# A change to a kernel

A Trainium2 kernel in raw Bass. Each change is traced through the code before it is run; then its result is given, and at the end why.

## The inputs

From the reference program:

~~~python
D_MODEL = 1024
BATCH = 1
SEQ = 512
DEPTH = 2
CHUNK = 64
Q_BLOCK = 128
HEAD_DIM = 64
N_HEADS_DIFF = 4
DIFF_V_DIM = 2 * HEAD_DIM
N_HEADS_SB = 8
N_HEADS_FOX = 8
W_DIFF = N_HEADS_DIFF * DIFF_V_DIM
W_SB = N_HEADS_SB * HEAD_DIM
W_FOX = N_HEADS_FOX * HEAD_DIM
D_MIX = W_DIFF + W_SB + W_FOX
ROT_DIM = HEAD_DIM // 4
ROPE_THETA = 500000.0
NORM_EPS = 1e-6
IN_SPLITS = [W_DIFF, W_DIFF, W_DIFF, W_DIFF,
             W_SB, W_SB, W_SB, W_SB,
             W_FOX, W_FOX, W_FOX, W_FOX,
             N_HEADS_FOX]
D_IN = sum(IN_SPLITS)
GRID_W = 64
CTX_LEN = 256
N_MIXERS = 4
EPS = 1e-6
NEG_INF = -1e30
F32 = jnp.float32
HY_ORDER = 2
HY_SHORT = 3
HY_EMB = 33
HY_FFN = 64
HY_FAST_DECAY = 0.3
HY_SLOW_DECAY = 1.5
HY_TARGET = 1e-2
HY_SHIFT = 0.05
SW_HQ = 16
SW_HKV = 4
SW_REP = SW_HQ // SW_HKV
SW_HD = 64
SW_WINDOW = 128
SW_BLOCK = SW_WINDOW
ROPE_BASE = 10000.0
GD_H = 8
GD_DK = 128
GD_DV = 128
GD_QK = GD_H * GD_DK
GD_V = GD_H * GD_DV
GD_CONV = 3
GD_CHUNK = 64
def setup_inputs(seed=0):
    out = dict(first_inputs(seed))
    for name, value in second_inputs(seed + 1).items():
        if name != "x":
            out[name + "_2"] = value
    return out
def setup_inputs(seed=0):
    import zlib
    import numpy as np
    out = dict(_drawn_inputs(seed))
    spreads = {}
    factors = {'diff_subln': 3.566,
     'ctx_2': 4.753,
     'ada_b_2': 3.944,
     'norm1_w_2': 8.0,
     'norm2_w_2': 39.707,
     'final_norm_w_2': 8.675,
     'hy_b_in_2': 7.938,
     'hy_short_b_2': 7.566,
     'hy_ffn_b1_2': 5.915,
     'hy_ffn_b2_2': 4.331,
     'hy_sin_freq_2': 8.0,
     'hy_b_out_2': 64.0,
     'sw_sink_2': 8.0}
    for name, (base, spread) in spreads.items():
        noise = np.random.default_rng([zlib.crc32(name.encode()), seed]).standard_normal(out[name].shape)
        drawn = base * np.exp(spread * noise) if base else spread * noise
        out[name] = jnp.asarray(drawn.astype(out[name].dtype))
    for name, factor in factors.items():
        out[name] = (out[name] * factor).astype(out[name].dtype)
    return out
~~~

## The kernel

This version passes the check below. Parts that the changes do not touch are left out, as marked.

~~~python
from contextlib import ExitStack
import math
import numpy as np
import concourse.bass as bass
from concourse import mybir
F32 = mybir.dt.float32
BF16 = mybir.dt.bfloat16
U32 = mybir.dt.uint32
ALU = mybir.AluOpType
ACT = mybir.ActivationFunctionType
AX_X = mybir.AxisListType.X
P = 128
D = 1024
KD = D // P
T = 512
TC = 256
DEPTH = 2
# ... lines 18 to 27 left out
WCH = 2048
# ... lines 29 to 42 left out
def shape_constants():
    c = {}
    c["ident"] = np.eye(P, dtype=np.float32)
    i, j = np.arange(P)[:, None], np.arange(P)[None, :]
    m = lambda ok: np.where(ok, 0.0, NEG).astype(np.float32)
    c["masks"] = np.concatenate([m(j // 64 <= i // 64), m(j < i), m(j <= i), m(j >= i)], axis=1)
    inv = np.float32(500000.0) ** (-np.arange(0, 16, 2, dtype=np.float32) / np.float32(16))
    ang = (np.arange(T, dtype=np.float32)[:, None] * inv[None, :]).astype(np.float32)
    cos, sin = np.cos(ang).T, np.sin(ang).T
    rc, rs = np.ones((64, T), np.float32), np.zeros((64, T), np.float32)
    rc[0:8], rc[32:40], rs[0:8], rs[32:40] = cos, cos, -sin, sin
    two = lambda a: np.concatenate([a, a], axis=0)
    c["rope"] = np.concatenate([two(rc), two(rs)], axis=1)
    row = np.repeat(np.arange(T // 64, dtype=np.float32), 64)
    col = np.tile(np.arange(64, dtype=np.float32), T // 64)
    inv = np.float32(10000.0) ** (-np.arange(16, dtype=np.float32) / np.float32(16))
    ang = np.concatenate([row[:, None] * inv, col[:, None] * inv], axis=-1).astype(np.float32)
    cos, sin = np.cos(ang).T, np.sin(ang).T
    c["axial"] = np.concatenate([two(np.concatenate([cos, cos])), two(np.concatenate([-sin, sin]))], axis=1).astype(np.float32)
    tiled = lambda a: a.reshape(-1, P, a.shape[1]).transpose(1, 0, 2).reshape(P, -1)
    for n, L in (("l", T), ("c", TC)):
        half = L // 2
        even, odd, t, s = 2 * np.arange(half), 2 * np.arange(half) + 1, np.arange(half), np.arange(half + 1)
        turn = lambda f, x: 2 * np.pi * ((x[:, None] * f[None, :]) % (4 * L)) / (4 * L)
        fwd = [np.cos(turn(even, 2 * t + 1)), np.cos(turn(odd, 2 * t + 1)),
               np.sin(turn(even, 2 * t + 1)), np.sin(turn(odd, 2 * t + 1))]
        fwd[2][:, 0] = np.where(t % 2, -1.0, 1.0)
# ... lines 70 to 76 stand in the diff
        packed[0, behind] = 1.0
        c[f"inv_{n}"] = packed.astype(np.float32)
        tt = np.linspace(0.0, 1.0, L, dtype=np.float32)[:, None]
        w = (np.float32(2.0 * math.pi) * np.arange(L, dtype=np.float32)[:, None] / np.float32(L)).astype(np.float32)
        fr = np.linspace(1e-4, 15, 16, dtype=np.float32)[None, :]
        fw_ = (fr * w).astype(np.float32)
        z = np.concatenate([tt, np.cos(fw_), -np.sin(fw_)], axis=-1)
        c[f"pos_{n}"] = np.ascontiguousarray(z.T).astype(np.float32)
# ... lines 85 to 91 stand in the diff
    c["token"] = np.repeat(number, 2, axis=1)
    return c
class Map:
    def __init__(self, at=0):
        self.at = at
    def take(self, n):
        a = self.at
        self.at += n
        return a
# ... lines 101 to 108 left out
class Engine:
    def __init__(self, e, name, sems):
        self.e, self.name, self.sems = e, name, sems
        self.counts = {}
        self.last = None
        sems.phase = 0
    def mark(self, sem=None):
        sem = sem or f"{self.name}_step"
        self.counts[sem] = self.counts.get(sem, 0) + 1
        self.last = (self.sems[sem], self.counts[sem])
        return self.sems[sem]
# ... lines 120 to 127 left out
    A.counts = {}
    A.last = None
def clear_last_phase(A):
    A.e.wait_ge(A.sems["arrived"], 3 * (A.sems.phase + 1))
    numbers = [sem.num for sem in A.sems.sets[A.sems.phase % 2].values()]
# ... lines 133 to 145 left out
def build(nc, a, out):
    with ExitStack() as ctx:
        S = Sems()
# ... lines 149 to 172 left out
        AR_ = total.at
        AR_END = 57040
        M = ctx.enter_context(nc.sbuf_tensor("mem", [P, AR_END], F32))
        ps = ctx.enter_context(nc.psum_tensor("ps", [P, 8, 512], F32))
        def v(at, *dims, p=P, p0=0):
            n = int(np.prod(dims))
            x = M[p0:p0 + p, at:at + n]
            if len(dims) == 2:
                x = x.rearrange("p (a b) -> p a b", b=dims[1])
            if len(dims) == 3:
                x = x.rearrange("p (a b c) -> p a b c", b=dims[1], c=dims[2])
            return x
# ... lines 185 to 196 left out
        MISC = v(MISC_, 96)
# ... lines 198 to 212 left out
        mm = nc.tensor.matmul
        tr = nc.tensor.transpose
        act = nc.scalar.activation
        tt, ts, stt = nc.vector.tensor_tensor, nc.vector.tensor_scalar, nc.vector.scalar_tensor_tensor
        class Stream:
            def __init__(self, e):
                self.e, self.n = e, 0
            def load(self, src):
# ... lines 221 to 223 left out
                if self.n in (DEPTH * N_HYB + 4, DEPTH * N_HYB + 5):
                    self.e.wait_ge(S["mod_used"], DEPTH * MOD_SLOTS)
# ... lines 226 to 248 left out
        H_PHASES = 3
# ... lines 250 to 313 left out
        def act_norm(A, src, sq, rs, n, bank, turn, loads=(), summed=False):
# ... lines 315 to 335 left out
        def pe_spread(A, rs, n, banks, at=0):
# ... lines 337 to 345 left out
        def pe_norm(A, sq, rs, n, bank, turn, banks=None):
# ... lines 347 to 380 left out
        SMALL = MISC[:, 32:96]
# ... lines 382 to 431 left out
        def pool_hyb_proj(A, l):
            gp = nc.gpsimd.tensor_tensor
            def made(out, x, y, op, sem):
                if A.last:
                    A.e.wait_ge(*A.last)
                gp(out, x, y, op).then_inc(A.mark(sem), 1)
# ... lines 438 to 509 left out
            def add(out, unit, x, sem="product_read"):
                A.e.wait_ge(S["product"], PRODUCT_NO[unit])
                tt(out, seven(l, unit), x, ALU.add).then_inc(A.mark(sem), 1)
# ... lines 513 to 770 left out
        def pe_attn(A):
            for s in range(len(UN) + LAG):
# ... lines 773 to 788 left out
                if s >= LAG:
# ... lines 790 to 795 left out
                    lo = 512 - (i + 1) * P if kind == 1 else 0
# ... lines 797 to 850 left out
        def dve_attn(A):
# ... lines 852 to 855 left out
                    nc.vector.tensor_copy(QT[:, pair, :], ps[:, 6 + hh % 2, :]).then_inc(A.mark("o_out"), 1)
# ... lines 857 to 862 left out
            for s in range(len(UN) + LAG + 1):
# ... lines 864 to 871 left out
                if 1 <= s <= len(UN):
# ... lines 873 to 877 left out
                    inv = SMALL[:, 40 + 2 * (u % 4):42 + 2 * (u % 4)]
# ... lines 879 to 887 left out
                    else:
                        p0, p1 = pset[:, 0, 0:kw], pset[:, 1, 0:kw]
                        nc.vector.reciprocal(inv, sums).then_inc(A.mark(), 1)
                        A.e.wait_ge(*A.last)
                        if kind == 0:
                            tt(inv[:, 1:2], inv[:, 1:2], SMALL[:, 5:6], ALU.mult).then_inc(A.mark(), 1)
                            A.e.wait_ge(*A.last)
                            ts(p1, p1, inv[:, 1:2], None, ALU.mult).then_inc(A.mark(), 1)
                            A.e.wait_ge(*A.last)
                            stt(p0, p0, inv[:, 0:1], p1, ALU.mult, ALU.add).then_inc(A.mark("weights"), 1)
                        else:
                            ts(p0, p0, inv[:, 0:1], None, ALU.mult).then_inc(A.mark(), 1)
                            ts(p1, p1, inv[:, 1:2], None, ALU.mult).then_inc(A.mark("weights"), 1)
# ... lines 901 to 905 left out
        def pe_hyb_out(A, st, l):
# ... lines 907 to 941 left out
            for k in range(KD):
                A.e.wait_ge(S["squares"], 4 + KD + k + 1)
                m = pe_sums(7, SQ[:, k, :], k == 0, k == KD - 1)
                if l + 1 < DEPTH:
                    A.e.wait_ge(S["f_ready"], k + 1)
# ... lines 947 to 962 left out
        def act_hyb_out(A, l):
# ... lines 964 to 976 left out
            for k in range(KD):
                A.e.wait_ge(S["b_ready"], k + 1)
                act(SQ[:, k, :], XT[:, k, :], ACT.Square).then_inc(A.mark("squares"), 1)
                if l + 1 < DEPTH:
                    gain = LS_ + (l + 1) * N_LV + LAYER_COLS["g_pre"][0] + k
                    act(EARLY[:, k, :], XT[:, k, :], ACT.Copy, scale=M[:, gain:gain + 1]).then_inc(A.mark("f_ready"), 1)
# ... lines 983 to 985 left out
        def dve_hyb_out(A):
# ... lines 987 to 989 left out
            for h in range(4):
                q = blocks(QT[:, h, :])
                stt(q, q, SMALL[:, 8:9], spread(HEAD_BANKS, h * P), ALU.mult, ALU.mult).then_inc(A.mark(), 1)
# ... lines 993 to 1010 left out
        def act_mod_norm(A, n, sq, rs, layer, which, turn, bank=7, loads=(), summed=False):
            L, X, H = side(n)
# ... lines 1013 to 1016 left out
        def dve_mod_norm(A, n, sq, rs, layer, which, norm, turn, banks, summed=False):
            L, X, H = side(n)
            sc = v(MOD_ + layer * 96, 48, 2)[:, (which + 1) * KD:(which + 2) * KD, n]
            g = MISC[:, 40:48]
            if not summed:
                dve_squares(A, X, sq)
            stt(g, sc, 1.0, gv(norm, layer * KD, KD), ALU.add, ALU.mult).then_inc(A.mark(), 1)
            dve_invert(A, rs, turn)
            A.e.wait_ge(S["spread"], turn)
            for k in range(KD):
                stt(blocks(H[:, k, :]), blocks(X[:, k, :]), g[:, k:k + 1], spread(banks), ALU.mult, ALU.mult)\
# ... lines 1028 to 1036 stand in the diff
        HEP, HEM, HOM, HOP = 2, 3, 1, 0
        FILTER_OF = (HEP, HEM, HOM, HOP)
        DATA_OF = (0, 1, 1, 0)
        class Hy:
            def __init__(s, n):
                s.n = n
                s.L = L = (T, TC)[n]
                s.H = L // 2
                s.tag = "lc"[n]
                s.norm_banks = ((2, 3, 4, 5), (2, 3))[n]
# ... lines 1047 to 1053 stand in the diff
                s.H2, s.HR = v(H2_, L + 1), v(HR_, L + 1)
                other = (HT_, HT_ + 2048)[n]
# ... lines 1056 to 1062 stand in the diff
        HYENAS = [Hy(0), Hy(1)]
        CX_HE = [v(at, 4, 512) for at in (HE_, HE_ + 2048)]
        CX_FOLD = v(INV_ + 516, 8, TC // 2).rearrange("p (a b) t -> p a b t", a=2)
        OUT_TMP = [v(U3_ + 10240 + 512 * i, 512) for i in range(4)]
        W3_AT, FB_AT = (W3_, FWD_ + 512), (FB_, FWD_ + 1024)
        OUT_BIAS, OUT_BIAS_C = MISC[:, 48:56], MISC[:, 24:32]
        def window_slot(e, y, n, j):
            at = DEPTH * N_HYB + sum(HY_SLOTS[:y.n]) + 12 + n * y.ne + j
            e.wait_ge(S[f"w_in{PLACE[at]}"], LANDED[at])
            return v(SLOT_AT[PLACE[at]], 4, 512)
        def load_filter_out(e, sem, n, at=0):
            c, o = UNITS[n]
            for d in range(2):
                lo = o * 2048 + d * 1024 + c * 512
                e.dma_start(v(W3_AT[at], 512, p=64, p0=64 * d), a["hy_ffn_w3_2"][:, lo:lo + 512]).then_inc(sem, 16)
# ... lines 1078 to 1086 stand in the diff
            w = window_slot(A.e, y, n, j)
            for m in range(4):
                A.e.wait_ge(S["filter_full"], done + m + 1)
                tt(y.HE[:, m, j, :], ps[:, bank + m, :], w[:, m, :], ALU.mult).then_inc(A.mark("filter_used"), 1)
# ... lines 1091 to 1116 stand in the diff
            for r in range(2):
                A.e.wait_ge(S["b_ready"], r + 1)
                act(v(H2_, L, p=(64, P)[r]), v(y.Q_, L, p=(64, P)[r]), ACT.Sin).then_inc(A.mark("c_ready"), 1)
            for j in range(24):
                A.e.wait_ge(S["psum_full"], j + 1)
                if j >= 2:
# ... lines 1123 to 1126 left out
                if j == 3:
                    A.e.wait_ge(S["e_ready"], 2)
# ... lines 1129 to 1134 left out
        def pe_hy_a(A, y, st):
            L = y.L
            if y.n:
                pe_norm(A, v(KS_, KD, L), v(y.Q_, L), L, 7, 1, y.norm_banks)
            else:
                A.e.wait_ge(S["inverted"], 1)
                pe_spread(A, v(y.Q_, L), L, y.norm_banks)
            _, _, H = side(y.n)
            for j in range(24):
# ... lines 1144 to 1155 left out
                if j == 0:
                    A.e.wait_ge(S["const_in"], 16 * 5)
                    mm(ps[0:64, 6, 0:L], v(FB_, 64, p=33), v(HR_, L, p=33), start=True, stop=True).then_inc(A.mark("e_ready"), 1)
                if j == 1:
                    A.e.wait_ge(S["c_ready"], 1)
                    mm(ps[:, 5, 0:L], v(FB_ + 64, P, p=64), v(H2_, L, p=64), start=True, stop=True).then_inc(A.mark("e_ready"), 1)
                for t in range(y.ne):
                    if j == FILTER_AT[t]:
# ... lines 1164 to 1166 left out
                        for m in range(4):
                            if t:
                                A.e.wait_ge(S["filter_used"], m + 1)
# ... lines 1170 to 1180 left out
        def dve_hy_a(A, y):
# ... lines 1182 to 1186 left out
            for r in range(2):
                A.e.wait_ge(S["e_ready"], r + 1)
# ... lines 1189 to 1197 left out
                stt(x, n, -PI2_HI, x, ALU.mult, ALU.add).then_inc(A.mark(), 1)
                A.e.wait_ge(*A.last)
                stt(x, n, -PI2_LO, x, ALU.mult, ALU.add).then_inc(A.mark(), 1)
                A.e.wait_ge(*A.last)
                ts(x, x, PI_IN, -PI_IN, ALU.min, ALU.max).then_inc(A.mark("b_ready"), 1)
                A.e.wait_ge(S["c_ready"], r + 1)
            nc.vector.memset(y.H2[:, L:L + 1], 0.0).then_inc(A.mark(), 1)
            A.e.wait_ge(*A.last)
            nc.vector.tensor_copy(y.HR, y.H2[:, ::-1]).then_inc(A.mark("i_ready"), 1)
# ... lines 1207 to 1211 left out
            for j in range(24):
                u, o = y.UT[j % 2], y.U3[:, j, :]
                A.e.wait_ge(S["act_out"], j + 1)
                ts(o, u[:, 1:L + 1], gv("hy_sw", 24 + j), gv("hy_sb", j), ALU.mult, ALU.add).then_inc(A.mark(), 1)
                A.e.wait_ge(*A.last)
                stt(o, u[:, 0:L], gv("hy_sw", j), o, ALU.mult, ALU.add).then_inc(A.mark(), 1)
                A.e.wait_ge(*A.last)
                stt(o, u[:, 2:L + 2], gv("hy_sw", 48 + j), o, ALU.mult, ALU.add).then_inc(A.mark("dve_out"), 1)
                for t in range(y.ne):
                    if j == FILTER_AT[t] + 1:
# ... lines 1222 to 1233 stand in the diff
                    A.e.wait_ge(S["turned_out"], 2 * ne * n)
                for i in range(4 * ne):
# ... lines 1236 to 1244 stand in the diff
                for j in range(ne):
                    for m in range(4):
                        if j:
                            A.e.wait_ge(S["filter_used"], 4 * (ne * (n - 1) + j - 1) + m + 1)
                        else:
                            A.e.wait_ge(S["act_out"], 4 * ne * n - 3 + m)
                        pe_filter(A, y, j, m, m)
            def turn(n):
                A.e.wait_ge(S["data_folded"], n + 1)
                for j in range(2 * ne):
                    A.e.wait_ge(S["filter_used" if n < LAST else "act_out"], 4 * ne * (n + 1) - 3 + j)
                    for b in range(4):
                        m = tr(ps[:, j, b * P:(b + 1) * P], y.FOLD[:, j // ne, b, j % ne * P:(j % ne + 1) * P], IDENT)
                    m.then_inc(A.mark("turned"), 1)
            def data(n):
                c, o = UNITS[n]
                A.e.wait_ge(S["turned_out"], 2 * ne * (n + 1))
                for i in range(2 * ne):
                    if n and i < 2:
# ... lines 1264 to 1275 stand in the diff
                for b in range(4):
                    bank = 4 + 2 * (b % 2)
                    cols = slice(b * P, (b + 1) * P)
                    sums = [ps[:, bank, :], ps[:, bank + 1, :]]
                    if b == 0:
                        A.e.wait_ge(S["product_read"], 2 * ne * (n + 1) - 1)
                    if b >= 2:
                        A.e.wait_ge(S["o_out"], 4 * n + b - 1)
                    for i in range(2 * ne):
# ... lines 1285 to 1288 left out
                        sine, lo, hi = (y.SIN_DC, 0, y.H + 2) if i == 0 else (y.INV[:, 2 + kind, g, 1:], 1, y.H + 1)
                        m = mm(sums[1 - kind][:, lo:hi], KS[:, 2 * ne + i, cols], sine, start=(i == 0), stop=(i == 2 * ne - 1))
                    m.then_inc(A.mark("o_full"), 1)
            for n in range(-1, LAST + 1):
                if n >= 0:
                    data(n)
                if n < LAST:
                    spectrum(n + 1)
                if n + 2 <= LAST:
                    filters(n + 2)
                if n < LAST:
# ... lines 1300 to 1303 left out
        def act_hy_b(A, y):
            ne = y.ne
            load_filter_out(A.e, S["filter_in"], 1)
            for n in range(-1, LAST + 1):
                if n < LAST:
# ... lines 1309 to 1320 left out
                    for j in range(2 * ne):
                        A.e.wait_ge(S["turned"], 2 * ne * (n + 1) + j + 1)
                        act(y.natural(c)[:, j, :], ps[:, j, :], ACT.Copy).then_inc(A.mark("turned_out"), 1)
                if n >= 0:
                    for b in range(4):
                        A.e.wait_ge(S["o_full"], 4 * n + b + 1)
                        if b >= 2:
                            A.e.wait_ge(S["o_out"], 4 * n + b - 1)
                        act(y.Q[:, 2 + b % 2, 0:y.H + 2], ps[:, 5 + 2 * (b % 2), 0:y.H + 2], ACT.Copy)\
                            .then_inc(A.mark("copied"), 1)
            end_phase(A)
        def dve_hy_b(A, y):
            ne, L, H = y.ne, y.L, y.H
            def products(n):
                KS = y.KS[n % 2]
                q = [y.Q[:, i, :] for i in range(4)]
                A.e.wait_ge(S["act_out"], 4 * ne * (n + 1))
                for i in range(2 * ne):
                    A.e.wait_ge(S["c_ready"], 2 * ne * n + i + 1)
# ... lines 1340 to 1347 left out
                    tt(kr, q[0], q[1], ALU.subtract).then_inc(A.mark(), 1)
                    if i == 0:
                        tt(ki, q[2], q[3], ALU.add).then_inc(A.mark(), 1)
                        A.e.wait_ge(*A.last)
                        nc.vector.tensor_copy(ki[0:1], q[0][0:1]).then_inc(A.mark(), 1)
                        ts(kr[0:1], q[1][0:1], -1.0, None, ALU.mult).then_inc(A.mark("d_ready"), 1)
# ... lines 1354 to 1366 stand in the diff
                    dve_filter(A, y, n, j, 4 * (ne * (n - 1) + j), 0, "b_ready")
            def gate(n, b):
                c, o = UNITS[n]
                z = y.U3[:, 4 * c + b, :]
                pa, pb = ps[:, 4 + 2 * (b % 2), 0:H + 1], y.Q[:, 2 + b % 2, 0:H + 1]
                dc = y.Q[:, 2 + b % 2, H + 1:H + 2]
# ... lines 1373 to 1396 stand in the diff
        def pe_ctx_b(A, st):
            H = CX.H
            def filters(n, bank):
                if n >= 2:
                    A.e.wait_ge(S["filter_in"], 48 * (n - 1))
                for m in range(4):
# ... lines 1403 to 1405 left out
            def turn(n):
                A.e.wait_ge(S["data_folded"], n + 1)
                if n:
                    A.e.wait_ge(S["filter_used"], 4 * n)
                for j in range(2):
                    for b in range(4):
                        m = tr(ps[:, j, b * P:(b + 1) * P], CX_FOLD[:, j, b, :], IDENT)
                    m.then_inc(A.mark("turned"), 1)
            def spectrum(n):
                if n:
                    A.e.wait_ge(S["filter_folded"], n)
                A.e.sem_inc(S["w_used"], 1)
                for i in range(4):
                    if i == 2:
                        A.e.wait_ge(S["turned_out"], 2 * (n + 1))
                    mm(ps[:, CX_BANKS[i], :], CX.FWD[:, i, 0, :], CX_HE[n % 2][:, FILTER_OF[i], :], start=True, stop=True)\
                        .then_inc(A.mark("psum_full"), 1)
            def data(n):
                c, o = UNITS[n]
                A.e.wait_ge(S["turned_out"], 2 * (n + 1))
                for i in range(2):
                    if n:
                        A.e.wait_ge(S["o_out"], 4 * n - 1 + i)
# ... lines 1429 to 1433 left out
                    m.then_inc(A.mark("c_ready"), 1)
            def inverse(n):
                KS = CX.KS[n % 2]
                for b in range(4):
# ... lines 1438 to 1440 left out
                    if b >= 2:
                        A.e.wait_ge(S["o_out"], 4 * n + b - 1)
# ... lines 1443 to 1451 left out
            def out_chunk(b, bank):
                at = CX_AT + 4 + b // 4 * 2
                for half in range(2):
                    A.e.wait_ge(S[f"w_in{PLACE[at + half]}"], LANDED[at + half])
# ... lines 1456 to 1464 left out
            A.e.wait_ge(S["filter_used"], 4)
# ... lines 1466 to 1481 left out
        def act_ctx_b(A):
            H = CX.H
            def turned(n):
                c = UNITS[n][0]
                for j in range(2):
                    A.e.wait_ge(S["turned"], 2 * n + j + 1)
                    act(CX.natural(c)[:, j, :], ps[:, j, :], ACT.Copy).then_inc(A.mark("turned_out"), 1)
# ... lines 1489 to 1510 left out
            for n in range(4):
# ... lines 1512 to 1515 left out
                for b in range(4):
                    A.e.wait_ge(S["o_full"], 4 * n + b + 1)
                    if b >= 2:
                        A.e.wait_ge(S["o_out"], 4 * n + b - 1)
                    act(CX.Q[:, 2 + b % 2, 0:H + 2], ps[:, 4 + 2 * (b % 2), 256:256 + H + 2], ACT.Copy).then_inc(A.mark("copied"), 1)
# ... lines 1521 to 1523 left out
        def dve_ctx_b(A):
            L, H = CX.L, CX.H
            q = [CX.Q[:, i, :] for i in range(4)]
            def fold(n):
                c = UNITS[n][0]
                if n:
                    A.e.wait_ge(S["turned"], 2 * n)
                for b in range(4):
                    u = CX.U3[:, 4 * c + b, :]
                    tt(CX_FOLD[:, 0, b, :], u[:, 0:H], u[:, H:L][:, ::-1], ALU.add).then_inc(A.mark(), 1)
                    tt(CX_FOLD[:, 1, b, :], u[:, 0:H], u[:, H:L][:, ::-1], ALU.subtract)\
                        .then_inc(A.mark("data_folded" if b == 3 else None), 1)
            def filters(n, bank):
                w = window_slot(A.e, CX, n, 0)
                HE = CX_HE[n % 2]
                if n >= 2:
                    A.e.wait_ge(S["psum_full"], 4 * (n - 1))
                for m in range(4):
                    A.e.wait_ge(S["filter_full"], 4 * (n - 1) + m + 1)
                    tt(HE[:, m, :], ps[:, CX_BANKS[m] if n >= 2 else bank + m, :], w[:, m, :], ALU.mult).then_inc(A.mark("filter_used"), 1)
                A.e.wait_ge(*A.last)
                tt(HE[0:1, 0, :], HE[0:1, 0, :], v(FB_AT[n % 2], 512, p=1), ALU.add).then_inc(A.mark("b_ready"), 1)
            def filter_fold(n, half):
                ra, rb, rc, rd = (CX_HE[n % 2][:, m, :] for m in range(4))
                x0, x1 = q[0], q[1]
                A.e.wait_ge(*A.last)
                if half == 0:
                    tt(x0, ra, rb, ALU.add).then_inc(A.mark(), 1)
                    tt(x1, ra, rb, ALU.subtract).then_inc(A.mark(), 1)
                    A.e.wait_ge(*A.last)
                    tt(ra, rc, rd, ALU.add).then_inc(A.mark(), 1)
                    tt(rb, rc, rd, ALU.subtract).then_inc(A.mark(), 1)
                else:
                    tt(rc, x0, ra, ALU.add).then_inc(A.mark(), 1)
                    tt(rd, x0, ra, ALU.subtract).then_inc(A.mark(), 1)
                    A.e.wait_ge(*A.last)
                    tt(ra, x1, rb, ALU.add).then_inc(A.mark(), 1)
                    tt(rb, x1, rb, ALU.subtract).then_inc(A.mark("filter_folded"), 1)
# ... lines 1562 to 1613 left out
        def pool_ctx_b(A):
            gp = nc.gpsimd.tensor_tensor
# ... lines 1616 to 1629 left out
        one = Map(AR_)
# ... lines 1631 to 1747 left out
        def dve_top(A, m_, n, row, turn, done, after_rounds=None, after_count=None):
# ... lines 1749 to 1791 left out
        def pe_gate_stat(A, m_, z, ks, ready):
            L, _, H = side(z)
# ... lines 1794 to 1832 left out
        def pe_gate_rows(A, z, groups, done):
            H = side(z)[2]
# ... lines 1835 to 1877 left out
        def dve_gate_shares(A, m_, z):
# ... lines 1879 to 1882 left out
            turned = ps[:, 7, 256 + P * z:384 + P * z].rearrange("p (g r) -> p g r", g=nt)
            nc.vector.tensor_copy(RINV[z], turned[:, :, 0]).then_inc(A.mark("e_ready"), 1)
# ... lines 1885 to 1893 left out
            inv = MISC[:, 64 + t0:64 + t0 + nt]
# ... lines 1895 to 1905 left out
        def pe_first_gate(A, m_, st):
# ... lines 1907 to 1925 left out
            turned = [0]
# ... lines 1927 to 2089 left out
        def dve_first_gate(A, m_):
# ... lines 2091 to 2109 left out
            def shares(z, nt, t0):
                A.e.wait_ge(S["probs"], z + 1)
                inv = MISC[:, 64 + t0:64 + t0 + nt]
# ... lines 2113 to 2207 left out
        def act_second_gate(A, m_):
            H = side(0)[2]
# ... lines 2210 to 2235 left out
        def pe_aux(A, m_, spot):
            for n in m_.spots.get(spot, ()):
# ... lines 2238 to 2240 left out
                lo, hi, wide = i * m_.group, (i + 1) * m_.group, m_.wide
# ... lines 2242 to 2255 left out
                elif kind in ("x", "xc") and i and m_.ctx:
                    half = j if kind == "xc" else j % 2
# ... lines 2258 to 2293 left out
        def act_aux(A, m_, spot):
            for n in m_.spots.get(spot, ()):
# ... lines 2296 to 2300 left out
                if kind == "x" and m_.ctx:
                    u, half = j // 2, j % 2
# ... lines 2303 to 2486 left out
        def act_moe_d(A, m_):
# ... lines 2488 to 2492 left out
            def turned(e):
# ... lines 2494 to 2529 left out
        def dve_moe_d(A, m_):
# ... lines 2531 to 2547 left out
            def scale(group):
                A.e.wait_ge(S["aux_full"], gathered(m_, group) + 1)
                for n in m_.sides:
                    L, cap, t0, _ = m_.side(n)
                    lo, hi = group * m_.group, (group + 1) * m_.group
# ... lines 2553 to 2639 left out
        def sw_dests(j):
# ... lines 2641 to 2647 left out
            lo = TC if n == 0 else 0
# ... lines 2649 to 2651 left out
        def pe_sw_a(A, st):
            pe_norm(A, SQW(T), v(RT2_, T), T, 7, 1, SW_BANKS[0])
            for j, (w, n, t) in enumerate(SWT):
                L, _, H = side(n)
# ... lines 2656 to 2750 left out
        def pe_sw_c(A):
            for s in range(len(SU) + SLAG):
                u = s - SLAG
                if s < len(SU):
# ... lines 2755 to 2759 left out
                    lo = TC + window(i)[0] * P
# ... lines 2761 to 2836 left out
        def dve_sw_c(A):
            def evac_o(w):
                A.e.wait_ge(S["o_full"], w + 1)
                for h in range(2):
                    g, i, _ = SU[4 * w + 2 * h]
                    src = turn_bank(("out", w, 0))[64 * h:64 * h + 64].rearrange("p (a b q) -> p a b q", a=2, b=2)
                    for rp in range(2):
                        nc.vector.tensor_copy(OS[64 * rp:64 * rp + 64, 2 * g:2 * g + 2, i * P:(i + 1) * P], src[:, :, rp, :])\
                            .then_inc(A.mark("o_out" if h and rp else None), 1)
            for s in range(len(SU) + SLAG):
                if s < len(SU):
# ... lines 2848 to 2857 left out
                    tt(MISC[:, 48 + at:50 + at], nm, sink, ALU.subtract).then_inc(A.mark("maxima"), 1)
# ... lines 2859 to 2990 left out
        def _(e):
            A = Engine(e, "dve", S)
            dve_setup(A)
            for l in range(DEPTH):
# ... lines 2995 to 2997 left out
            dve_hy_a(A, HYENAS[0])
            dve_hy_b(A, HYENAS[0])
            dve_hy_a(A, HYENAS[1])
# ... lines 3001 to 3005 left out
            dve_second_gate(A, MOES[1])
            dve_moe_d(A, MOES[1])
            dve_final(A)
        @block.gpsimd
        def _(e):
            A = Engine(e, "pool", S)
# ... lines 3012 to 3017 stand in the diff
                    pool_first_gate(A)
                if p == PHASES_TO_SWA - 1:
                    pool_experts(A, MOES[0])
                clear_last_phase(A)
def pack_vectors(inp):
    f = lambda x: np.asarray(x, np.float32)
    col = lambda x: f(x).reshape(-1, P).T
    def short(x):
        x = f(x)
        o = np.zeros((P, x.shape[-1]), np.float32)
# ... lines 3028 to 3030 left out
    for l in range(DEPTH):
        li = 0.8 - 0.6 * math.exp(-0.3 * l)
        parts = {
            "g_pre": col(inp["pre_norm"][l]), "g_post": col(inp["post_norm"][l]), "subln": col(inp["diff_subln"][l]),
            "lam_vec": short(f(inp["diff_lambda"][l]).T), "f_bias": short(f(inp["forget_bias"][l])[:, None]),
            "lam_init": np.full((P, 1), li, np.float32), "one_minus": np.full((P, 1), 1.0 - li, np.float32),
            "ada_b": col(inp["ada_b_2"][l]),
        }
        lvs.append(np.concatenate([parts[n] for n in LAYER_COLS], axis=1))
    one0 = np.zeros((P, 1), np.float32)
# ... lines 3041 to 3053 left out
    return (np.ascontiguousarray(gvec, dtype=np.float32),
            np.ascontiguousarray(np.concatenate(lvs, axis=1), dtype=np.float32))
# ... lines 3056 to 3067 left out
def expert_slots(gate, up, down, halves_first):
    out = np.empty((gate.shape[0], 12, P, WCH), np.float32)
    split = lambda w: w.reshape(-1, 2, 4, P, 2, 512).transpose(4, 1, 0, 3, 2, 5).reshape(2, 2, -1, P, WCH)
    g, u, d = split(gate), split(up), split(down)
    pairs = ((g, u, 0, 0), (g, u, 1, 1), (d, d, 0, 1)) if halves_first else ((g, g, 0, 1), (u, u, 0, 1), (d, d, 0, 1))
    for at, (x, y, cx, cy) in enumerate(pairs):
        for half in range(2):
# ... lines 3075 to 3114 left out
~~~

## The check

Each version is built for the chip and then run in the instruction-level simulator with its race detector on. The run must end, and the outputs must be finite and agree with the reference within bounds. A version can fail by a data race, a semaphore race, a deadlock, NaN or inf, wrong values, a read of memory that it has not written, or a refusal by the build. The simulator fills memory that was never written with NaN and refuses most reads of bytes that still belong to an earlier tile. The race detector takes semaphore waits and drains, with what follows from them, as order. Queue order serves between TensorE's matmuls and transposes, except in the row-tile case below; on another engine it does not order a compute instruction's write after an earlier compute instruction's read, whatever the distance. It also counts as data races, when nothing orders them, two engines on one PSUM bank and 32-partition quadrant, reads included; two matmuls from different row tiles of one tiling mode into one bank and quadrant; and two Pool instructions in which different Q7 cores both read or both write the same 16 partitions, the cores being counted from each operand's start partition. A wait on an engine's compute instruction covers its earlier compute instructions. Most reads of SBUF or PSUM bytes last written under another tensor's name are refused, padding included.

## Change 1, to the kernel above

~~~diff
--- before.py
+++ after.py
@@ -70,7 +70,16 @@
         inv = [np.cos(turn(2 * s, even)), np.cos(turn(2 * s, odd)), np.sin(turn(2 * s, even)), np.sin(turn(2 * s, odd))]
         inv[0][0] = np.where(s % 2, -1.0, 1.0)
         inv[2][0] = 0.0
-        c[f"fwd_{n}"] = np.concatenate([tiled(x) for x in fwd], axis=1).astype(np.float32)
+        times = t
+        if n == "l":
+            times = np.concatenate([t[:P], t[:P - 1:-1]])
+            split = np.concatenate([t[0::2], t[1::2]])
+            inv[0], inv[2] = inv[0][split], inv[2][split]
+            even_part = lambda x: x[:P][:, split]
+            c["fwd_l"] = np.concatenate([even_part(fwd[0]), even_part(fwd[2]), tiled(fwd[1][times]), tiled(fwd[3][times])],
+                                        axis=1).astype(np.float32)
+        else:
+            c[f"fwd_{n}"] = np.concatenate([tiled(x) for x in fwd], axis=1).astype(np.float32)
         packed = np.concatenate([tiled(x) for x in inv], axis=1)
         behind = 2 * packed.shape[1] // 4 + half + 1
         packed[:, behind] = 0.0
@@ -85,7 +94,7 @@
         deltas = np.abs(np.linspace(math.log(1e-2) / 1.5, math.log(1e-2) / 0.3, D, dtype=np.float32))
         win = np.zeros((L + 1, D), np.float32)
         win[:L] = np.exp(-tt * deltas) + np.float32(0.05)
-        four = np.stack([win[t], win[t + 1], win[L - 1 - t], win[L - t]], axis=1)
+        four = np.stack([win[times], win[times + 1], win[L - 1 - times], win[L - times]], axis=1)
         c[f"win_{n}"] = np.ascontiguousarray(four.reshape(-1, P, 4, 2, 512).transpose(3, 0, 1, 2, 4).reshape(-1, P, WCH))
     c["iota"] = np.broadcast_to(np.arange(T, dtype=np.float32), (P, T)).copy()
     number = np.arange(P, dtype=np.float32)[:, None] + P * np.array([*range(T // P), *range(TC // P)], np.float32)[None, :]
@@ -1028,9 +1037,10 @@
                     .then_inc(A.mark("scaled"), 1)
             A.e.wait_ge(*A.last)
         ym = Map(AR_)
-        U3_, FWD_, INV_ = ym.take(24 * 512), ym.take(4 * 2 * 256), ym.take(4 * 2 * 257)
+        U3_, FWD_, INV_ = ym.take(24 * 512), ym.take(2 * 256 + 2 * 512), ym.take(4 * 2 * 257)
         KS_, HE_, H2_, HR_ = ym.take(4096), ym.take(4096), ym.take(513), ym.take(513)
         W3_, FB_ = ym.take(512), ym.take(512)
+        FOLD_, EVEN_, FS_ = ym.take(2048), ym.take(2048), ym.take(1024)
         assert ym.at <= AR_END, ym.at
         FB = v(FB_, 512, p=1)
         UNITS = [(0, 0), (1, 0), (0, 1), (1, 1)]
@@ -1047,7 +1057,11 @@
                 s.ne = L // P // 2
                 s.U3_ = U3_ + 4096 * n
                 s.U3 = v(s.U3_, 24, L)
-                s.FWD = v(FWD_, 4, s.ne * s.H).rearrange("p a (t f) -> p a t f", f=s.H)
+                if n:
+                    s.FWD = v(FWD_, 4, s.ne * s.H).rearrange("p a (t f) -> p a t f", f=s.H)
+                else:
+                    s.FWD_EVEN = v(FWD_, 4, P).rearrange("p (a g) f -> p a g f", a=2)
+                    s.FWD_ODD = v(FWD_ + 512, 4, 256).rearrange("p (a t) f -> p a t f", a=2)
                 s.INV = v(INV_, 4, s.ne * (s.H + 1)).rearrange("p a (f t) -> p a f t", t=s.H + 1)
                 s.SIN_DC = v(INV_ + 2 * s.ne * (s.H + 1), s.H + 2)
                 s.HE = v(HE_, 4, s.ne * 512).rearrange("p a (t n) -> p a t n", n=512)
@@ -1056,7 +1070,9 @@
                 s.KS = [v(KS_, 4 * s.ne, 512), v(other, 4 * s.ne, 512)]
                 s.Q_ = (HT_ + KD * T, HT_)[n]
                 s.Q = v(s.Q_, 4, 512)
-                s.FOLD = v(s.Q_, 8, s.H).rearrange("p (a b) t -> p a b t", a=2)
+                if n == 0:
+                    s.FOLD = v(FOLD_, 8, s.H).rearrange("p (a b) t -> p a b t", a=2)
+                    s.EVEN = v(EVEN_, 4, 512)
                 s.UT = [v(KS_ + i * 516, L + 2) for i in range(2)]
             def natural(s, c):
                 return v(s.U3_ + 4 * c * s.L, 2 * s.ne, 512)
@@ -1078,9 +1094,8 @@
             e.dma_start(v(FB_AT[at], 512, p=1), a["hy_filter_bias_2"][o:o + 1, c * 512:(c + 1) * 512]).then_inc(sem, 16)
         def pe_filter(A, y, j, m, bank, at=0):
             r = 64 * (m % 2)
-            lo = j * P
-            h = (y.H2, y.H2, y.HR, y.HR)[m]
-            lo += (0, 1, 1, 0)[m]
+            lo = (0, 1, 1, 0)[m] if j == 0 else (257, 256, 256, 257)[m]
+            h = (y.HR, y.H2)[(m < 2) == (j == 0)]
             mm(ps[:, bank, :], h[r:r + 64, lo:lo + P], v(W3_AT[at], 512, p=64, p0=r), start=True, stop=True)\
                 .then_inc(A.mark("filter_full"), 1)
         def dve_filter(A, y, n, j, done, bank, biased=None):
@@ -1091,26 +1106,39 @@
             if j == 0:
                 A.e.wait_ge(*A.last)
                 tt(y.HE[0:1, 0, 0, :], y.HE[0:1, 0, 0, :], FB, ALU.add).then_inc(A.mark(biased), 1)
+        def filter_fold(A, add, y, j, half, x0, x1, sem=None):
+            ra, rb, rc, rd = (y.HE[:, m, j, :] for m in range(4))
+            def made(out, one, two, op, sem=None):
+                add(out, one, two, op).then_inc(A.mark(sem), 1)
+            if A.last:
+                A.e.wait_ge(*A.last)
+            if half == 0:
+                made(x0, ra, rb, ALU.add)
+                made(x1, ra, rb, ALU.subtract)
+                A.e.wait_ge(*A.last)
+                made(ra, rc, rd, ALU.add)
+                made(rb, rc, rd, ALU.subtract)
+            else:
+                made(rc, x0, ra, ALU.add)
+                made(rd, x0, ra, ALU.subtract)
+                A.e.wait_ge(*A.last)
+                made(ra, x1, rb, ALU.add)
+                made(rb, x1, rb, ALU.subtract, sem)
         def dve_filter_fold(A, y, j, half):
-            ra, rb, rc, rd = (y.HE[:, m, j, :] for m in range(4))
-            x0, x1 = y.Q[:, 0, :], y.Q[:, 1, :]
+            filter_fold(A, tt, y, j, half, y.Q[:, 0, :], y.Q[:, 1, :], "filter_folded" if y.n else None)
+        def dve_filter_split(A, y):
             A.e.wait_ge(*A.last)
-            if half == 0:
-                tt(x0, ra, rb, ALU.add).then_inc(A.mark(), 1)
-                tt(x1, ra, rb, ALU.subtract).then_inc(A.mark(), 1)
-                A.e.wait_ge(*A.last)
-                tt(ra, rc, rd, ALU.add).then_inc(A.mark(), 1)
-                tt(rb, rc, rd, ALU.subtract).then_inc(A.mark(), 1)
-            else:
-                tt(rc, x0, ra, ALU.add).then_inc(A.mark(), 1)
-                tt(rd, x0, ra, ALU.subtract).then_inc(A.mark(), 1)
-                A.e.wait_ge(*A.last)
-                tt(ra, x1, rb, ALU.add).then_inc(A.mark(), 1)
-                tt(rb, x1, rb, ALU.subtract).then_inc(A.mark("filter_folded"), 1)
+            for m in (HEP, HOM):
+                one, two = y.HE[:, m, 0, :], y.HE[:, m, 1, :]
+                tt(two, one, two, ALU.subtract).then_inc(A.mark(), 1)
+            A.e.wait_ge(*A.last)
+            for m in (HEP, HOM):
+                one, two = y.HE[:, m, 0, :], y.HE[:, m, 1, :]
+                stt(one, one, 2.0, two, ALU.mult, ALU.subtract).then_inc(A.mark("filter_folded" if m == HOM else None), 1)
         def act_hy_a(A, y):
             e = A.e
             L = y.L
-            pairs = [(v(FWD_, 4 * y.ne * y.H), a[f"k_fwd_{y.tag}"]), (v(INV_, 4 * y.ne * (y.H + 1)), a[f"k_inv_{y.tag}"]),
+            pairs = [(v(FWD_, (4 * y.H, 6 * y.H)[1 - y.n]), a[f"k_fwd_{y.tag}"]), (v(INV_, 4 * y.ne * (y.H + 1)), a[f"k_inv_{y.tag}"]),
                      (v(HR_, L, p=33), a[f"k_pos_{y.tag}"]), (v(FB_, 64, p=33), a["hy_ffn_w1_2"]),
                      (v(FB_ + 64, P, p=64), a["hy_ffn_w2_2"])]
             act_mod_norm(A, y.n, v(KS_, KD, L), v(y.Q_, L), 0, 0, 1, loads=pairs, summed=not y.n)
@@ -1222,12 +1250,15 @@
                         dve_filter(A, y, 0, t, 4 * t, 4)
                         dve_filter_fold(A, y, t, 0)
                         dve_filter_fold(A, y, t, 1)
+                        if t:
+                            dve_filter_split(A, y)
             end_phase(A)
         LAST = len(UNITS) - 1
         def pe_hy_b(A, y, st):
             ne = y.ne
             def spectrum(n):
-                A.e.wait_ge(S["filter_folded"], ne * n)
+                if n:
+                    A.e.wait_ge(S["filter_folded"], n)
                 A.e.sem_inc(S["w_used"], ne)
                 st.n += ne
                 if n:
@@ -1236,9 +1267,13 @@
                     kind, g = i // ne, i % ne
                     if i >= 4:
                         A.e.wait_ge(S["act_out"], 4 * ne * n + i - 3)
-                    for t in range(ne):
-                        m = mm(ps[:, i % 4, :], y.FWD[:, kind, t, g * P:(g + 1) * P], y.HE[:, FILTER_OF[kind], t, :],
-                               start=(t == 0), stop=(t == ne - 1))
+                    if kind % 2 == 0:
+                        m = mm(ps[:, i % 4, :], y.FWD_EVEN[:, kind // 2, g, :], y.HE[:, FILTER_OF[kind], g ^ kind // 2, :],
+                               start=True, stop=True)
+                    else:
+                        for t in range(ne):
+                            m = mm(ps[:, i % 4, :], y.FWD_ODD[:, kind // 2, t, g * P:(g + 1) * P], y.HE[:, FILTER_OF[kind], t, :],
+                                   start=(t == 0), stop=(t == ne - 1))
                     m.then_inc(A.mark("psum_full"), 1)
             def filters(n):
                 A.e.wait_ge(S["filter_in"], 48 * n)
@@ -1264,12 +1299,18 @@
                         A.e.wait_ge(S["o_out"], 4 * n - 1 + i)
                     if i >= 2:
                         A.e.wait_ge(S["product_read"], 2 * ne * n + i - 1)
+                    if i == 0:
+                        A.e.wait_ge(S["e_ready"], n + 1)
                     for part in range(2):
                         kind = 2 * part + i // ne
                         g = i % ne
-                        for t in range(ne):
-                            m = mm(ps[:, 4 + 2 * (i % 2) + part, :], y.FWD[:, kind, t, g * P:(g + 1) * P],
-                                   y.natural(c)[:, DATA_OF[kind] * ne + t, :], start=(t == 0), stop=(t == ne - 1))
+                        if kind % 2 == 0:
+                            m = mm(ps[:, 4 + 2 * (i % 2) + part, :], y.FWD_EVEN[:, part, g, :], y.EVEN[:, 2 * part + g, :],
+                                   start=True, stop=True)
+                        else:
+                            for t in range(ne):
+                                m = mm(ps[:, 4 + 2 * (i % 2) + part, :], y.FWD_ODD[:, part, t, g * P:(g + 1) * P],
+                                       y.natural(c)[:, DATA_OF[kind] * ne + t, :], start=(t == 0), stop=(t == ne - 1))
                     m.then_inc(A.mark("c_ready"), 1)
             def inverse(n):
                 KS = y.KS[n % 2]
@@ -1354,13 +1395,13 @@
                     else:
                         tt(ki, q[2], q[3], ALU.add).then_inc(A.mark("d_ready"), 1)
                     A.e.wait_ge(*A.last)
-            def fold(n):
-                c = UNITS[n][0]
-                for b in range(4):
-                    u = y.U3[:, 4 * c + b, :]
-                    tt(y.FOLD[:, 0, b, :], u[:, 0:H], u[:, H:L][:, ::-1], ALU.add).then_inc(A.mark(), 1)
-                    tt(y.FOLD[:, 1, b, :], u[:, 0:H], u[:, H:L][:, ::-1], ALU.subtract)\
-                        .then_inc(A.mark("data_folded" if b == 3 else None), 1)
+            def even(n):
+                A.e.wait_ge(S["turned_out"], 2 * ne * (n + 1))
+                N = y.natural(UNITS[n][0])
+                if n:
+                    A.e.wait_ge(S["c_ready"], 2 * ne * n)
+                for i, (t, op) in enumerate(((0, ALU.add), (0, ALU.subtract), (2, ALU.subtract), (2, ALU.add))):
+                    tt(y.EVEN[:, i, :], N[:, t, :], N[:, t + 1, :], op).then_inc(A.mark("e_ready" if i == 3 else None), 1)
             def filters(n):
                 A.e.wait_ge(S["psum_full"], 4 * ne * n)
                 for j in range(ne):
@@ -1373,24 +1414,56 @@
                 A.e.wait_ge(S["copied"], 4 * n + b + 1)
                 stt(z[:, 0:H], pa[:, 1:H + 1], dc, pb[:, 1:H + 1], ALU.add, ALU.add).then_inc(A.mark(), 1)
                 stt(z[:, H:L][:, ::-1], pa[:, 0:H], dc, pb[:, 0:H], ALU.add, ALU.subtract).then_inc(A.mark("o_out"), 1)
-                A.e.wait_ge(*A.last)
-                tt(z, z, y.U3[:, 8 * (o + 1) + 4 * c + b, :], ALU.mult).then_inc(A.mark(), 1)
+                if n >= 2:
+                    A.e.wait_ge(*A.last)
+                    tt(z, z, y.U3[:, 8 * (o + 1) + 4 * c + b, :], ALU.mult).then_inc(A.mark(), 1)
             for n in range(-1, LAST + 1):
                 if n >= 0:
                     products(n)
-                if n < LAST:
-                    fold(n + 1)
+                else:
+                    hy_fold(A, tt, 0)
                 if n + 2 <= LAST:
                     filters(n + 2)
-                if n < 0:
-                    A.e.wait_ge(S["turned"], 2 * ne)
                 for b in range(4):
                     if n >= 0:
                         gate(n, b)
-                    if n + 2 <= LAST and b < 2 * ne:
-                        dve_filter_fold(A, y, b // 2, b % 2)
+                    if n + 2 <= LAST and b < 2:
+                        dve_filter_fold(A, y, 0, b)
+                    if n < LAST and b == 1:
+                        even(n + 1)
+                if n + 2 <= LAST:
+                    A.e.wait_ge(S["f_ready"], n + 2)
+                    dve_filter_split(A, y)
                 A.e.wait_ge(*A.last)
             end_phase(A)
+        def hy_fold(A, add, n):
+            y = HYENAS[0]
+            for b in range(4):
+                u = y.U3[:, 4 * UNITS[n][0] + b, :]
+                for a_, op in enumerate((ALU.add, ALU.subtract)):
+                    out = y.FOLD[:, a_, b, :]
+                    add(out[:, 0:P], u[:, 0:P], u[:, T - P:T][:, ::-1], op).then_inc(A.mark(), 1)
+                    add(out[:, P:2 * P], u[:, P:2 * P][:, ::-1], u[:, 2 * P:3 * P], op)\
+                        .then_inc(A.mark("data_folded" if a_ and b == 3 else None), 1)
+        def pool_hy_b(A):
+            y = HYENAS[0]
+            gp = nc.gpsimd.tensor_tensor
+            x0, x1 = v(FS_, 512), v(FS_ + 512, 512)
+            A.last, A.counts = None, {}
+            for n in range(-1, LAST):
+                if n + 2 <= LAST:
+                    A.e.wait_ge(S["filter_used"], 8 * (n + 2))
+                    filter_fold(A, gp, y, 1, 0, x0, x1)
+                    filter_fold(A, gp, y, 1, 1, x0, x1, "f_ready")
+                if 0 <= n < 2:
+                    for b in range(4):
+                        z = y.U3[:, 4 * UNITS[n][0] + b, :]
+                        A.e.wait_ge(S["o_out"], 4 * n + b + 1)
+                        gp(z, z, y.U3[:, 8 + 4 * UNITS[n][0] + b, :], ALU.mult).then_inc(A.mark(), 1)
+                    A.e.wait_ge(*A.last)
+                if n >= 0:
+                    A.e.wait_ge(S["turned"], 4 * (n + 1))
+                    hy_fold(A, gp, n + 1)
         CX = HYENAS[1]
         CX_BANKS = (2, 3, 0, 1)
         CX_AT = DEPTH * N_HYB + HY_SLOTS[0] + 12
@@ -3012,6 +3085,8 @@
             for p in range(PHASES_TO_SWA + 3):
                 if p in (1, 1 + H_PHASES):
                     pool_hyb_proj(A, p // H_PHASES)
+                if p == 2 + DEPTH * H_PHASES:
+                    pool_hy_b(A)
                 if p == PHASES_TO_SWA - 3:
                     pool_ctx_b(A)
                 if p == PHASES_TO_SWA - 2:
~~~

### Trace

1. Hunks in order.
   - Constants: `fwd_l` becomes two 128-row even parts plus two tiled odd parts. Rows of `inv[0]`, `inv[2]` are permuted by `split`, window rows by `times`.
   - Map: `FWD_` goes from 2048 to 1536 columns; `FOLD_`, `EVEN_`, `FS_` are new.
   - `Hy`: views `FWD_EVEN`, `FWD_ODD`, `FOLD`, `EVEN`.
   - `pe_filter`: reversed source for j=1.
   - `filter_fold` is shared by two engines; `dve_filter_split` is new and takes over `filter_folded`. The `FWD_` load length changes.
   - `dve_hy_a` calls the split.
   - `pe_hy_b`: single matmuls for even kinds, a wait on `e_ready`, and `filter_folded` at n.
   - `dve_hy_b`: `fold` becomes `even`; the gate multiply stays only for n>=2; a wait on `turned` goes.
   - `hy_fold` and `pool_hy_b` are new (semaphores `f_ready`, `data_folded`, `filter_used`, `o_out`, `turned`), called at phase 2 + 6 = 8.

2. Do the new constant sizes fit their loads? For n=0, H=256. The even parts are 256 + 256 columns and each tiled odd part is 512, so 1536 in all, equal to `6 * y.H`. For n=1, `4 * y.H` is 512. `FB_AT[1]` at `FWD_ + 1024` ends at 1536. `CX_FOLD` covers INV_+516 to INV_+1540, inside 2056. The map grows by 5120 - 512 = 4608 columns; `AR_` is not printed, so the total cannot be formed.

3. Is the even symmetry right? With angle π(2t+1)m/512, the partner of t is 255-t, and the angle becomes πm - θ. Cosine therefore takes sum for even m and difference for odd m; sine takes difference, then sum. The replaced sine column m=0 is (-1)^t, which flips sign, so difference. `even` builds add, subtract, subtract, add, indexed by `2 * part + g`. `split` puts even m in g=0. These agree.

4. Does the fold lay tile 1 out backwards? `u[:, P:2 * P][:, ::-1]` with `u[:, 2 * P:3 * P]` gives row k the samples 255-k and 256+k, whose indices sum to 511. `times` in its second half is 255 down to 128. These match.

5. Does the filter agree? HR[i] = H2[512-i]. For j=1 and t=255-k, m=0 needs H2[255-k] = HR[257+k]; m=1 needs HR[256+k]; m=2 needs H2[256+k]; m=3 needs H2[257+k]. The list `(257, 256, 256, 257)` and the choice `(m < 2) == (j == 0)` give exactly these. After the split, tile 0 holds the sum, since 2a - (a-b) = a+b, and tile 1 the difference. `g ^ kind // 2` picks sum, difference for cosine and difference, sum for sine. The values hold.

6. Semaphore counts. `e_ready` rises once per `even`, and `data(n)` waits n+1. Pool marks `f_ready` at n=-1, 0, 1, and VectorE waits 1, 2, 3. `filter_folded` reaches 1 before `spectrum(1)`. `data_folded` is raised first by VectorE for unit 0, then by Pool for units 1 to 3. Pool's local count after its first fold is 1 although the real value is 2, so the wait at its n=1 `filter_fold` is weaker than meant. That `filter_fold` touches FS_ and HE tile 1, not FOLD, and the next pool_step wait covers the fold before FOLD is rewritten. No conflict arises from that weak wait.

7. First trip, n=-1. VectorE runs `hy_fold(A, tt, 0)`, so `data_folded` is 1. `filters(1)` raises `filter_used` to 8. `turn(0)` needs `data_folded` 1 and `filter_used` 5 to 8; both come. ScalarE then gives `turned_out` 4. `even(0)` waits 2*2*1 = 4 and passes. Pool has passed `filter_used` 8 and given `f_ready` 1, so the split passes. This trip completes.

8. Next trip, n=0: who makes `data_folded` 2? Only Pool, with `hy_fold(A, gp, n + 1)` at its n=0. Before it stands `if 0 <= n < 2:`, whose loop runs `A.e.wait_ge(S["o_out"], 4 * n + b + 1)` for b = 0..3. So Pool does not fold unit 1 until `o_out` is 4. `o_out` rises once per gate, by the second `stt`; thus gates (0,0) to (0,3) must all have run.

9. Can gates (0,2) and (0,3) run? In the VectorE loop at n=0, b=1, after `gate(0, 1)`, comes `even(n + 1)`, which is `even(1)`. Its first line waits `turned_out` at 2*2*2 = 8. `turned_out` 5 to 8 come from ScalarE after `turned` 5 to 8, which PE makes in `turn(1)`. That begins with `A.e.wait_ge(S["data_folded"], n + 1)`, i.e. 2. The chain closes:
   - VectorE sits in `even(1)` ahead of `gate(0, 2)`;
   - Pool needs `o_out` 3 and 4 from the gates behind that wait;
   - PE needs Pool's fold;
   - ScalarE needs PE.

   Could another increment free it? VectorE folds only when n<0 (the `else` branch calls `hy_fold(A, tt, 0)`), and `turned_out` in this phase is printed only in ScalarE's loop.

10. The same loop is also blocked elsewhere. ScalarE at n=0 waits `turned` up to 8 in its `if n < LAST:` block before the `if n >= 0:` block that marks `copied`. `gate(0, 0)` waits `copied` 1. So even the first gate cannot run: `o_out` stays at 0 and Pool stops at its first product wait. In the kernel before the change, `fold(n + 1)` ran on VectorE right after `products(n)`, before any gate, so unit 1's turn never depended on unit 0's gates. Folding unit 1 needs no product of unit 0: it reads U3 rows 4 to 7, and gate 0 writes rows 0 to 3. The cycle comes from queue order alone. PE's lines 1300 to 1303 are left out, but no order there can help, since ScalarE's printed order already closes the cycle.

11. Remaining places. In Pool's `filter_fold`, `made(ra, x1, rb, ALU.add)` reads rb and the next instruction overwrites it with no wait between. VectorE had the same pair before. Each Q7 core does its share of one instruction before the next, per the Trainium skill's GPSIMD page, and both operands span the same partitions, so the hardware hazard is absent; the detector may still report it on Pool. It is a possible earlier finding, not a certain one. Pool's operands are all in SBUF and its reversed reads are ordinary negative steps, so the rule that GpSimd cannot touch PSUM is kept.

12. Weighing. The arithmetic traces through. The wait cycle in steps 8 to 10 holds on every schedule, in the second trip of the phase. The rb pair is only a possible race report. The forecast is a hang: VectorE, ScalarE, PE and Pool wait on one another with `data_folded` at 1 and `o_out` at 0.

Verdict before the run: it deadlocks (chance of passing: 3 in 100).

### Result

The version deadlocked.

~~~text
DeadlockException: Deadlock detected!
simulate(): machine quiescent with 27 timeline(s) still parked — deadlock:
  core 0 I-12997: parked on SemWait { wait: SyncWait { sync_type: semaphore, id: 152, ant_name: Some("turned_a"), wait_mode: sem_ge_imm, wait_value: Some(5), wait_reg: None }, receive_overhead_ns: 8 }
  core 0 I-17085: parked on SemWait { wait: SyncWait { sync_type: semaphore, id: 182, ant_name: Some("copied_a"), wait_mode: sem_ge_imm, wait_value: Some(1), wait_reg: None }, receive_overhead_ns: 7 }
[cut]
~~~

## Trying a fix

Steps 8 to 10 found it: `turned_a` at 5 is ScalarE awaiting `turn(1)`, `copied_a` at 1 is VectorE in `gate(0, 0)`; the rest of the list is cut. Pool must fold unit n+1 before its `o_out` waits; only unit n-1's products must precede that fold.

~~~diff
--- before.py
+++ after.py
@@ -1456,4 +1456,7 @@
                     filter_fold(A, gp, y, 1, 0, x0, x1)
                     filter_fold(A, gp, y, 1, 1, x0, x1, "f_ready")
+                if n >= 0:
+                    A.e.wait_ge(S["turned"], 4 * (n + 1))
+                    hy_fold(A, gp, n + 1)
                 if 0 <= n < 2:
                     for b in range(4):
@@ -1462,7 +1465,4 @@
                         gp(z, z, y.U3[:, 8 + 4 * UNITS[n][0] + b, :], ALU.mult).then_inc(A.mark(), 1)
                     A.e.wait_ge(*A.last)
-                if n >= 0:
-                    A.e.wait_ge(S["turned"], 4 * (n + 1))
-                    hy_fold(A, gp, n + 1)
         CX = HYENAS[1]
         CX_BANKS = (2, 3, 0, 1)
~~~

Fold 1 now needs only `turned` 4 and `filter_used` 16, which no gate precedes. Folds 2 and 3 still follow the products of units 0 and 1 and the wait behind them. That `pool_step` wait also covers each fold, so the low local `data_folded` count is never waited on. Left over are Pool's unwaited `rb` pair, a possible race report, and the left-out lines; a pass is likely. Chance of passing: 80 in 100.

The patched version deadlocked.

~~~text
DeadlockException: Deadlock detected!
simulate(): machine quiescent with 30 timeline(s) still parked — deadlock:
  core 0 I-13495: parked on SemWait { wait: SyncWait { sync_type: semaphore, id: 183, ant_name: Some("aux_full_a"), wait_mode: sem_ge_imm, wait_value: Some(7), wait_reg: None }, receive_overhead_ns: 8 }
  core 0 I-13497: parked on DeviceAcquire { device: Engine { engine: Activation, component: WAIT_STAGE }, role: OTHER, parts: DeviceParts { mask: 65535, mode: 0 } }
  core 0 I-13499: parked on DeviceAcquire { device: Engine { engine: Activation, component: WAIT_STAGE }, role: OTHER, parts: DeviceParts { mask: 65535, mode: 0 } }
  core 0 I-13500: parked on DeviceAcquire { device: Engine { engine: Activation, component: WAIT_STAGE }, role: OTHER, parts: DeviceParts { mask: 65535, mode: 0 } }
[cut]
~~~

### A second try, on top of the first

The first fault is gone: ScalarE now waits for `aux_full_a` at 7, a count of the later expert phases, so `pool_hy_b` has likely ended; the cut list hides the root. The arithmetic of the new waits closes, and what the change can still carry forward is Pool's record. `pool_hy_b` leaves `A.counts` with 3 for `f_ready`, 3 for `data_folded` and a large `pool_step`, and `A.last` on `data_folded`. Pool never calls `end_phase`, whose printed lines empty both. Between phases it calls only `clear_last_phase`, which zeroes the semaphores. A later Pool function that likely starts without a reset would wait for counts that are never reached. The repair can hand later functions the record they had before the change; saving and restoring it inside `pool_hy_b` does that without touching left-out code.

~~~diff
--- before.py
+++ after.py
@@ -1450,4 +1450,5 @@
             gp = nc.gpsimd.tensor_tensor
             x0, x1 = v(FS_, 512), v(FS_ + 512, 512)
+            kept = A.last, A.counts
             A.last, A.counts = None, {}
             for n in range(-1, LAST):
@@ -1465,4 +1466,5 @@
                         gp(z, z, y.U3[:, 8 + 4 * UNITS[n][0] + b, :], ALU.mult).then_inc(A.mark(), 1)
                     A.e.wait_ge(*A.last)
+            A.last, A.counts = kept
         CX = HYENAS[1]
         CX_BANKS = (2, 3, 0, 1)
~~~

Later Pool functions then build exactly the waits they had in the version that passed, so no stale count can hold `pool_experts`. Restoring loses no order: VectorE and PE wait for the last `f_ready` and `data_folded` before the phase ends. The risk is that the later functions already reset their counts, in which case the stall has another source among the left-out lines and the run deadlocks again. Chance of passing: 57 in 100.

The patched version passed the check.

The run confirms both edits together, in the simulator and not on a chip. They cure the cycle and the carried count and add no wait. Fold 1 still stands behind `filter_used` 16, though `turned` 4 would free it. Which later Pool function met the stale record, that no left-out Pool code calls `end_phase`, and that `clear_last_phase` zeroes without emptying the record, are guesses at left-out lines. "Never waited on" can be read off the printed lines only for `pool_hy_b` itself. The first try is wrong that the `pool_step` wait covers each fold: none follows the fold of unit 3, at n=2, and PE's wait for `data_folded` 4 covers that one. Resetting the record in `clear_last_phase` is another likely place.

## Why change 1 failed

Two rules decide the case. The first is in the code: queues run in order, so a wait placed ahead of work delays that work as well. Before the change, VectorE's `fold(n + 1)` stood ahead of every gate of unit n, which kept the cycle open. The patch restores that order on Pool: units 2 and 3 are still folded after the products of units 0 and 1 that they read.

The second fault lay behind it. `mark` counts increments while the kernel is built, and in that record each count that a wait uses has to agree with semaphores that are cleared between phases. If the record keeps an earlier phase's counts, a later wait can ask for more increments than the phase makes. Before the change no `pool_hy_b` added to Pool's record.

The Trainium skill's page on debugging hangs names unsatisfiable waits as a cause, so a chip would likely hang on either fault too (not run).

The trace in hindsight. The forecast of a hang was right. Step 10 decided it.

Step 9 is false in "VectorE sits in `even(1)` ahead of `gate(0, 2)`": VectorE parks earlier, in `gate(0, 0)` at `copied` 1. Step 10 corrects it.

Step 6 traced Pool's local counts inside `pool_hy_b` but not past its end. The weighing in step 12 names no second hang; the first try's run showed one, and it went once Pool's record was restored.

Step 11's rb pair remains in the patched version, since `filter_fold` is unchanged. Its pass settles that the detector did not report it; a chip was not run.

To carry over. When work moves to another engine's queue, list the waits that stand ahead of it there and trace whether any of them depends on that same work's output; then check what counts the moved work leaves behind for that engine's later phases.
